# A change to a kernel

A Trainium2 kernel in Tile for eight cores. Each change is traced through the code before it is run; then its result is given, and at the end why.

## The inputs

From the reference program:

~~~python
D_MODEL = 1024
BATCH = 1
SEQ = 512
DEPTH = 2
CHUNK = 64
Q_BLOCK = 128
EPS = 1e-6
ML_HEADS = 4
ML_HD = 256
ML_W = ML_HEADS * ML_HD
ML_CONV = 4
GLA_HEADS = 4
GLA_DK = 64
GLA_DV = 128
GLA_WK = GLA_HEADS * GLA_DK
GLA_W = GLA_HEADS * GLA_DV
GLA_RANK = 16
GLA_TAU = 16.0
DSA_HEADS = 4
DSA_HD = 128
DSA_W = DSA_HEADS * DSA_HD
IDX_HEADS = 8
IDX_DIM = 64
TOPK_MAX = 256
REL_BUCKETS = 32
REL_MAX_DIST = 128
D_MIX = ML_W + GLA_W + DSA_W
COLUMN_LAYOUT = (
    ('ml_q', ML_W), ('ml_k', ML_W), ('ml_v', ML_W), ('ml_o', ML_W), ('ml_z', ML_W),
    ('ml_i', ML_HEADS), ('ml_f', ML_HEADS),
    ('gla_q', GLA_WK), ('gla_k', GLA_WK), ('gla_v', GLA_W), ('gla_a', GLA_RANK), ('gla_r', GLA_W),
    ('dsa_q', DSA_W), ('dsa_k', DSA_W), ('dsa_v', DSA_W), ('dsa_z', DSA_W),
    ('idx_q', IDX_HEADS * IDX_DIM), ('idx_k', IDX_DIM), ('idx_w', IDX_HEADS),
)
N_IN = sum(width for _, width in COLUMN_LAYOUT)
kernel_name = 'hybrid_mlstm_gla_dsa_block'
def setup_float32(seed: int = 0) -> dict:
    key = jax.random.key(0)
    ks = jax.random.split(key, 16)
    f32 = jnp.float32
    def nrm(k, shape, scale):
        return jax.random.normal(k, shape, f32) * scale
    x = nrm(ks[0], (BATCH, SEQ, D_MODEL), 1.0)
    norm_g = 1.0 + nrm(ks[1], (DEPTH, D_MODEL), 0.02)
    w_in = nrm(ks[2], (DEPTH, D_MODEL, N_IN), D_MODEL ** -0.5)
    ml_conv_w = nrm(ks[3], (DEPTH, ML_CONV, 2 * ML_W), ML_CONV ** -0.5)
    ml_conv_b = nrm(ks[4], (DEPTH, 2 * ML_W), 0.02)
    ml_b_i = nrm(ks[5], (DEPTH, ML_HEADS), 0.1)
    ml_b_f = jnp.linspace(3.0, 6.0, ML_HEADS, dtype=f32)[None, :] + nrm(ks[6], (DEPTH, ML_HEADS), 0.1)
    ml_norm_g = 1.0 + nrm(ks[7], (DEPTH, ML_W), 0.02)
    gla_w_a = nrm(ks[8], (DEPTH, GLA_RANK, GLA_WK), GLA_RANK ** -0.5)
    gla_b_a = nrm(ks[9], (DEPTH, GLA_WK), 0.02)
    gla_norm_g = 1.0 + nrm(ks[10], (DEPTH, GLA_W), 0.02)
    dsa_q_g = 1.0 + nrm(ks[11], (DEPTH, DSA_HD), 0.02)
    dsa_k_g = 1.0 + nrm(ks[12], (DEPTH, DSA_HD), 0.02)
    w_out = nrm(ks[13], (DEPTH, D_MIX, D_MODEL), D_MIX ** -0.5)
    rel_bias = nrm(ks[14], (REL_BUCKETS, DSA_HEADS), 0.2)
    return {'x': x, 'norm_g': norm_g, 'w_in': w_in, 'ml_conv_w': ml_conv_w, 'ml_conv_b': ml_conv_b,
            'ml_b_i': ml_b_i, 'ml_b_f': ml_b_f, 'ml_norm_g': ml_norm_g, 'gla_w_a': gla_w_a,
            'gla_b_a': gla_b_a, 'gla_norm_g': gla_norm_g, 'dsa_q_g': dsa_q_g, 'dsa_k_g': dsa_k_g,
            'w_out': w_out, 'rel_bias': rel_bias}
def setup_float32(seed=0):
    import zlib
    import numpy as np
    out = dict(_drawn_inputs(seed))
    spreads = {}
    factors = {'ml_conv_b': 7.647,
     'ml_b_i': 64.0,
     'ml_norm_g': 4.67,
     'gla_b_a': 8.0,
     'gla_norm_g': 7.009,
     'dsa_q_g': 8.0,
     'dsa_k_g': 8.0,
     'rel_bias': 19.316}
    for name, (base, spread) in spreads.items():
        noise = np.random.default_rng([zlib.crc32(name.encode()), seed]).standard_normal(out[name].shape)
        drawn = base * np.exp(spread * noise) if base else spread * noise
        out[name] = jnp.asarray(drawn.astype(out[name].dtype))
    for name, factor in factors.items():
        out[name] = (out[name] * factor).astype(out[name].dtype)
    return out
def setup_inputs():
    return {k: jnp.asarray(v).astype(jnp.bfloat16) for k, v in setup_float32(0).items()}
~~~

## The kernel

This version passes the check below. Parts that the changes do not touch are left out, as marked.

~~~python
import math
import numpy as np
import ml_dtypes
from concourse import mybir, bass
from concourse.libnrt import get_dma_mask_from_physical, logical_to_physical_core_id
ACT = mybir.ActivationFunctionType
ALU = mybir.AluOpType
AX = mybir.AxisListType
bf = mybir.dt.bfloat16
f32 = mybir.dt.float32
EPS = 1e-6
G8 = [list(range(8))]
# ... lines 13 to 24 left out
NR = 8
# ... lines 26 to 54 left out
def kernel(tc, ins, outs):
    nc = tc.nc
    V, S, P, T, SY = nc.vector, nc.scalar, nc.gpsimd, nc.tensor, nc.sync
    pid = nc.partition_id()
    hd = pid % 4
# ... lines 60 to 64 left out
    c_rev = nc.inline_tensor(np.ascontiguousarray(np.eye(128, dtype=b16)[::-1]), name="c_rev")
    c_tri = nc.inline_tensor(np.concatenate([tri, (1.0 - tri) * np.float32(1e30)], 1).astype(np.float32), name="c_tri")
    mid = (r <= 63).astype(np.float32)[:, None]
    c_trd = nc.inline_tensor(np.concatenate([tri - mid, mid, 1.0 - mid, np.ones((128, 1), np.float32)], 1).astype(np.float32), name="c_trd")
# ... lines 69 to 75 left out
    c_io = nc.inline_tensor(np.concatenate([np.tile(np.arange(8.0), (128, 1)), np.where(r < 64, -1 / 16, 1 / 16)[:, None], np.where(r < 64, np.log(0.125), 0.0)[:, None]], 1).astype(np.float32), name="c_io")
    with tc.sbuf_pool(name="sb", bufs=1) as sp, tc.psum_pool(name="ps", bufs=1) as pp, tc.tile_pool(name="dr", bufs=1, space=bass.MemoryType.DRAM) as dp:
# ... lines 78 to 86 left out
        def st(shape, dt=f32, name=None, **kw):
            return pools[-1].tile(list(shape), dt, name=name, **kw)
# ... lines 89 to 91 left out
        def local(fn, nm, *a):
            with tc.sbuf_pool(name=nm, bufs=1, reuse_waits="tile") as q:
                pools.append(q)
                fn(*a)
                pools.pop()
        xs = st([128, 4, 1024], bf, "xs", tag="big")
        xv = ins["x"][0].rearrange("(n p) d -> p n d", p=128)
        idb = st([128, 128], bf, "idb")
        S.dma_start(out=idb[:], in_=c_idb[:, :])
        for n in range(4):
            SY.dma_start(out=xs[:, n, :], in_=xv[:, n, :])
# ... lines 103 to 113 left out
        S.dma_start(out=g0[:], in_=ins["norm_g"][0].rearrange("(k p) -> p k", p=128))
        S.dma_start(out=ohs[:], in_=c_oh[:, bass.ds(384 - hd * 128, 640)])
        S.dma_start(out=rbs[:], in_=ins["rel_bias"][:, :])
# ... lines 117 to 120 left out
        trd = st([128, 131], f32, "trd")
# ... lines 122 to 129 left out
        onecol = st([128, 1], bf, "onecol")
        V.memset(onecol[:], 1.0)
# ... lines 132 to 134 left out
        wo = []
        ysA = st([128, 512], bf, "ysA")
        ysB = [st([128, 256], bf, f"ysB{a}") for a in range(2)]
        kvs = st([128, 1024], bf, "kvs")
        P.memset(kvs[:], 0.0)
        scr = dp.tile([2560], bf, name="scr")
        g0f = st([128, 8], f32, "g0f")
        def warm_pe(k, ps=None):
            if ps is None:
                ps = mm()
            for _ in range(k):
                T.matmul(ps[:], lhsT=wz[:, 0:128], rhs=wz[:], start=True, stop=True)
        def rsq(out, in_, n):
            P.tensor_scalar(out, in_, 1.0 / n, EPS, ALU.mult, ALU.add)
            P.tensor_tensor(out=out, in0=out, in1=mhalf[: out.shape[0], : out.shape[1]], op=ALU.pow)
        rs = st([128, 4], f32, "rs")
        hrs = st([128, 4], f32, "hrs")
        rs2 = st([128, 4], f32, "rs2")
        rsh = st([128, 4], f32, "rsh")
        rbc = st([128, 512], f32, "rbc")
        PE = mybir.EngineType.PE
        POOL = mybir.EngineType.Pool
        def rs_vec():
            V.tensor_scalar(hrs[:], rs[:], 0.5, None, ALU.mult)
            V.tensor_tensor(rs2[:], rs[:], rs[:], ALU.mult)
# ... lines 160 to 166 stand in the diff
            r2 = st([128, 2, 4], bf, "rs_hl")
            rb = st([128, 2, 4, 128], bf, "rb_hl")
            V.tensor_copy(r2[:, 0, :], rs[:])
            V.tensor_tensor(r2[:, 1, :], rs[:], r2[:, 0, :], ALU.subtract)
            V.tensor_copy(rb[:], r2[:].unsqueeze(3).to_broadcast([128, 2, 4, 128]))
            return rb
        def rs_spread(ps, rb):
            for n in range(4):
                for a in range(2):
                    T.matmul(ps[:, n * 128:(n + 1) * 128], lhsT=rb[:, a, n, :], rhs=idb[:], start=a == 0, stop=a == 1)
        bsb = st([4, 640], bf, "bsb")
        rev = st([128, 128], bf, "rev")
# ... lines 179 to 185 stand in the diff
        PRE.__enter__()
        wps = ac()
        warm_pe(5, wps)
        def sq(n):
            S.activation(sqj[:], xs[:, n, :], ACT.Square, accum_out=ss[:, n:n + 1])
        pts = [pp.tile([128, 2, 512], bf, name="xt", tag=tg, bufs=nb) for tg, nb in (("mm", 4),) * 4 + (("tp", 2),) * 2 + (("ac", 2),)]
        where = [(0, 0), (0, 1), (1, 0), (2, 0), (3, 0), (4, 0), (5, 0), (6, 0)]
        xt = [pts[a][:, b, :] for a, b in where]
        for n in range(4):
            for k in range(8):
                T.transpose(xt[k][:, n * 128:(n + 1) * 128], xs[:, n, k * 128:(k + 1) * 128], idb[:])
            if n < 3:
                warm_pe(2, wps)
        sq(0)
        sq(1)
        V.tensor_copy(g0f[:], g0[:])
        V.scalar_tensor_tensor(sqd[:], xs[:, 2, :], 1.0, xs[:, 2, :], ALU.mult, ALU.mult, accum_out=ss[:, 2:3])
# ... lines 203 to 211 stand in the diff
        P.memset(W[0][0:1, 0, 0:512], 0.0)
# ... lines 213 to 224 stand in the diff
        def ml_loads(l):
            def ld(nm):
                o, i = load(l, ML[nm], bass.ds(hd * 256 + OFF["ml_" + nm], 256), 256)
                SY.dma_start(out=o, in_=i)
            c = Ctx()
            for nm, col in (("dk", "dsa_k"), ("dv", "dsa_v")):
                o, i = load(l, ML[nm], bass.ds(hd * 128 + OFF[col], 128), 128)
                SY.dma_start(out=o, in_=i)
            c.cw = perm([128, 4, 4], bf, f"cw{l}")
            c.cb = perm([128, 4], bf, f"cb{l}")
            if l == 0:
                SY.dma_start(out=idf[:], in_=c_idf[:, :])
            for m in ("i", "f"):
                o, i = load(l, ML[m], bass.ds(hd + OFF["ml_" + m], 1), 1)
                SY.dma_start(out=o, in_=i)
            ld("z")
            for a in range(2):
                SY.dma_start(out=c.cb[:, 2 * a:2 * a + 2], in_=ins["ml_conv_b"][l][bass.ds(hd * 256 + a * 1024, 256)].rearrange("(d p) -> p d", p=128))
                for d in range(2):
                    SY.dma_start(out=c.cw[:, a * 2 + d, :], in_=ins["ml_conv_w"][l][:, bass.ds(hd * 256 + a * 1024 + d * 128, 128)].rearrange("j p -> p j"))
            c.bif = perm([128, 2], bf, f"bif{l}")
            SY.dma_start(out=c.bif[:, 0:1], in_=ins["ml_b_i"][l:l + 1, bass.ds(hd, 1)].partition_broadcast(128))
            SY.dma_start(out=c.bif[:, 1:2], in_=ins["ml_b_f"][l:l + 1, bass.ds(hd, 1)].partition_broadcast(128))
            ld("k")
            ld("q")
            for nm in ("v", "o"):
                ld(nm)
            c.g = perm([128, 2], bf, f"mlg{l}")
            SY.dma_start(out=c.g[:], in_=ins["ml_norm_g"][l][bass.ds(hd * 256, 256)].rearrange("(d p) -> p d", p=128))
            return c
        def gd_loads(l, c, part):
            def small(o, i):
                SY.dma_start(out=o, in_=i)
            def head(nm, col, n):
                o, i = load(l, GD[nm], bass.ds(hd * n + OFF[col], n), n)
                SY.dma_start(out=o, in_=i)
            if part == 0:
                c.wa = perm([17, 128], bf, f"wa{l}")
                c.small = perm([128, 4], bf, f"gsm{l}")
                c.ikk = sp.tile([128, 8, 128], bf, name=f"ikk{l}", tag=f"ikk{l}")
                o, i = load(l, GD["iw"], slice(OFF["idx_w"], OFF["idx_w"] + 8), 8)
                wv = ins["w_in"][l].rearrange("(k p) c -> p k c", p=128)[:, :, OFF["idx_k"]:OFF["idx_k"] + 64]
                for a in range(2):
                    SY.dma_start(out=c.ikk[:, :, a * 64:(a + 1) * 64], in_=wv)
                o2, i2 = load(l, GD["ga"], slice(OFF["gla_a"], OFF["gla_a"] + 16), 16)
                SY.dma_start(out=o2, in_=i2)
                SY.dma_start(out=o, in_=i)
                for a in range(2):
                    o, i = load(l, a * 256, slice(OFF["idx_q"] + a * 256, OFF["idx_q"] + a * 256 + 256), 256)
                    SY.dma_start(out=o, in_=i)
            elif part == 1:
                head("gv", "gla_v", 128)
                head("gr", "gla_r", 128)
            elif part == 2:
                head("gq", "gla_q", 64)
                head("gk", "gla_k", 64)
            elif part == 5:
                for a in range(2):
                    small(c.wa[0:16, a * 64:(a + 1) * 64], ins["gla_w_a"][l][:, bass.ds(hd * 64, 64)])
                    small(c.wa[16:17, a * 64:(a + 1) * 64], ins["gla_b_a"][l:l + 1, bass.ds(hd * 64, 64)])
            elif part == 6:
                small(c.small[:, 1:2], ins["gla_norm_g"][l][bass.ds(hd * 128, 128)].unsqueeze(1))
                small(c.small[:, 2:3], ins["dsa_q_g"][l].unsqueeze(1))
                small(c.small[:, 3:4], ins["dsa_k_g"][l].unsqueeze(1))
            else:
                nm = "q" if part == 3 else "z"
                o, i = load(l, GD["d" + nm], slice(OFF["dsa_" + nm], OFF["dsa_" + nm] + 512), 512)
                SY.dma_start(out=o, in_=i)
        def wo_loads(l):
            cs = bass.ds(pid * 128, 128)
            w = ins["w_out"][l]
            for a in range(2):
                SY.dma_start(out=wo[-1][:, 8 * a:8 * a + 8, :], in_=w[1024 * a:1024 * a + 1024, cs].rearrange("(k p) c -> p k c", p=128))
        def proj(c, w, ct):
# ... lines 299 to 304 left out
            c.pres[ct] = pre
        def ml1(l, c):
            w = W[l]
            c.pres = {}
# ... lines 309 to 318 left out
            for n in range(4):
# ... lines 320 to 322 left out
                S.activation(jk[:], ps[:, 0:128], ACT.Square, scale=rs[:, n:n + 1], accum_out=ssk[:, n:n + 1])
                S.activation(kf[:, n, :], ps[:, 0:128], ACT.Copy, scale=rs[:, n:n + 1])
                V.tensor_scalar(kvs[:, 512 + n * 128:640 + n * 128], ps[:, 128:256], rs[:, n:n + 1], None, ALU.mult)
# ... lines 326 to 330 left out
            def pb_(n):
# ... lines 332 to 336 left out
                S.activation(tz[:], pb[:, 0:256], ACT.Tanh, scale=hrs[:, n:n + 1])
                V.scalar_tensor_tensor(c.zz[:, n, :], tz[:], 1.0, pb[:, 0:256], ALU.add, ALU.mult)
            pr = ac()
            rs_spread(pr, rb)
            S.activation(rbc[:], pr[:], ACT.Copy)
# ... lines 342 to 347 left out
            S.activation(kvs[:, 0:512], pt[:], ACT.Copy)
            pb_(3)
        def ml2(l, c, send_a):
# ... lines 351 to 394 left out
            def pa_(n):
                pa = mm()
# ... lines 397 to 426 left out
            def gate2():
# ... lines 428 to 434 left out
                V.tensor_tensor(c.Md[:], Mb[:], mskf.unsqueeze(1).to_broadcast([128, 4, 128]), ALU.add)
# ... lines 436 to 438 left out
                V.tensor_reduce(Mc[:], mx[:], AX.X, ALU.add)
                V.tensor_tensor(Mc[:], Mc[:], Fs[:], ALU.add)
                c.fl = st([128, 4], f32, "fl")
                S.activation(c.fl[:], Mc[:], ACT.Exp, scale=-1.0)
# ... lines 443 to 460 left out
            with tc.manual_schedule(engines={mybir.EngineType.DVE, mybir.EngineType.Activation}):
                ml_tail(c, w, send_a)
        def ml_e(c):
            c.E = []
            for i in range(4):
                n = 512 - 128 * i
                E = st([128, n], f32, f"E{i}", tag=f"E{i}")
                S.activation(E[:, 0:128], c.Md[:, i, :], ACT.Exp, scale=-1.0, bias=c.a[:, i:i + 1])
                if i < 3:
                    S.activation(E[:, 128:], c.Mf[:, 128 * (i + 1):], ACT.Exp, scale=-1.0, bias=c.a[:, i:i + 1])
                c.E.append(E)
            c.Wt = []
        def ml_qk(c, i):
# ... lines 474 to 479 left out
            c.Wt.append(wt)
# ... lines 481 to 488 left out
        def ml_tail(c, w, send_a):
            w4, den, ssr, t2, yb, fl, nd = c.w4, c.den, c.ssr, c.t2, c.yb, c.fl, c.nd
            def pa_mm(pa, n, ks):
                for k in ks:
                    T.matmul(pa[:], lhsT=Xn(k, n), rhs=w[:, k, 512:1024], start=k == 0, stop=k == 7)
            def pa_ev(pa, n):
                S.activation(c.vt[:, n, 0:256], pa[:, 0:256], ACT.Copy, scale=rs[:, n:n + 1])
                S.activation(c.to[:, n, :], pa[:, 256:512], ACT.Tanh, scale=hrs[:, n:n + 1])
# ... lines 497 to 501 left out
            def gated(n, ps):
                V.tensor_copy(den[:, n:n + 1], ps[:, 256:257])
                V.scalar_tensor_tensor(w4[:, n, :], c.to[:, n, :], 1.0, ps[:, 0:256], ALU.add, ALU.mult)
                S.activation(c.junk[:], w4[:, n, :], ACT.Square, accum_out=ssr[:, n:n + 1])
# ... lines 506 to 511 left out
            def t2f(r):
                V.scalar_tensor_tensor(t2[:, r], ssr[:, r], 1.0 / 256.0, den[:, r], ALU.mult, ALU.add)
# ... lines 514 to 550 left out
            V.tensor_scalar(ysA[:, 256:512], pt[1][:], c.gf[:, 1:2], None, ALU.mult)
            ps3 = pv(3)
            S.activation(ysA[:, 0:256], pt[0][:], ACT.Copy, scale=c.gf[:, 0:1])
            send_a()
# ... lines 555 to 557 left out
            den_c(r1)
            t2f(r1)
            ybf(V, 2)
            ybf(V, 3)
            ndf(2)
            ndf(3)
            pt = out_mm(2)
            S.activation(ysB[0][:], pt[0][:], ACT.Copy, scale=c.gf[:, 0:1])
            V.tensor_scalar(ysB[1][:], pt[1][:], c.gf[:, 1:2], None, ALU.mult)
# ... lines 567 to 576 stand in the diff
            P.memset(iqT[:], 0.0)
            c.ro = keep([128, 2], f32, "ro")
            V.tensor_copy(c.ro[:, 0:1], rs[:, bass.ds(hd, 1)])
            V.tensor_copy(c.ro[:, 1:2], hrs[:, bass.ds(hd, 1)])
            c.epr = epr = keep([128, 1], f32, "epr")
            V.tensor_scalar(epr[:], c.ro[:, 0:1], c.ro[:, 0:1], 1.0 / EPS, ALU.mult, ALU.mult)
            V.reciprocal(epr[:], epr[:])
            ps = mm()
            for k in range(8):
                T.matmul(ps[:], lhsT=ikk[:, k, :], rhs=Xr(k), start=k == 0, stop=k == 7)
            c.ikT = ikT = keep([128, 512], bf, "ikT")
            V.tensor_copy(ikT[:], ps[:])
            c.rb = rs_bcast()
            pw = ac((128, 8))
            for k in range(8):
                T.matmul(pw[:], lhsT=c.xo[:, k, :], rhs=w[:, k, GD["iw"]:GD["iw"] + 8], start=k == 0, stop=k == 7)
            c.aiw = aiw = keep([128, 8], f32, "aiw")
            c.sgn = sgn = keep([128, 8], bf, "sgn")
            S.activation(aiw[:], pw[:], ACT.Abs)
            S.activation(sgn[:], pw[:], ACT.Sign)
            c.at = at = keep([128, 4, 16], bf, "at")
            pga = tpf((128, 64))
            for n in range(4):
                for k in range(8):
                    T.matmul(pga[:, n * 16:(n + 1) * 16], lhsT=Xn(k, n), rhs=w[:, k, GD["ga"]:GD["ga"] + 16], start=k == 0, stop=k == 7)
            for n in range(4):
                S.activation(at[:, n, :], pga[:, n * 16:(n + 1) * 16], ACT.Copy, scale=rs[:, n:n + 1])
            if l == 0:
                for a, b in ((0, 512), (512, 640)):
                    ps = (mm, ac)[a // 512]((4, b - a))
                    T.matmul(ps[:], lhsT=rbs[:], rhs=ohs[:, a:b], start=True, stop=True)
                    S.activation(bsb[:, a:b], ps[:], ACT.Copy)
        def bias_stores(part):
            if part == 0:
                SY.dma_start(out=scr[:].rearrange("(h k) -> h k", h=4), in_=bsb[:])
                return
            row = scr[:]
            for h in range(4):
                SY.dma_start(out=biasT[:, h, :], in_=bass.AP(row.tensor, row.offset + h * 640, [[1, 128], [1, 512]]))
        def bis(c, i, jf):
            s, cnt, xx, ux = c.s, c.cnt, c.xx, c.ux
            if i == 0:
                V.tensor_scalar(jf[:], s[:], 2.0 ** (NR - 1), 0.0, ALU.is_ge, ALU.add, accum_out=cnt[:, 0:1])
                V.tensor_scalar(xx[:, 1:2], cnt[:, 0:1], 127.5, 0.5, ALU.is_ge, ALU.add)
            else:
                V.scalar_tensor_tensor(jf[:], s[:], 2.0 ** (i - NR), xx[:, i:i + 1].to_broadcast([128, 512]), ALU.mult, ALU.is_ge, accum_out=cnt[:, i:i + 1])
                V.tensor_scalar(ux[:, i:i + 1], xx[:, i:i + 1], 2.0, 0.5 if i < NR - 1 else 1.0, ALU.mult, ALU.subtract)
                V.scalar_tensor_tensor(xx[:, i + 1:i + 2], cnt[:, i:i + 1], 127.5, ux[:, i:i + 1], ALU.is_ge, ALU.add)
        CUT = 8
        def gd2(l, c):
# ... lines 627 to 630 left out
            for q2 in range(2):
                ps = mm((128, 256))
                for q in range(2):
                    for k in range(8):
                        o = GD["iq"] + (q2 * 2 + q) * 128
                        T.matmul(ps[:, q * 128:(q + 1) * 128], lhsT=w[:, k, o:o + 128], rhs=c.xo[:, k, :], start=k == 0, stop=k == 7)
                pv2 = ps[:].rearrange("p (a b) -> p a b", a=2)
                S.activation(iqT[0:64, 4 * q2:4 * q2 + 4:2, :], pv2[0:64], ACT.Copy)
                S.activation(iqT[64:128, 4 * q2 + 1:4 * q2 + 4:2, :], pv2[64:128], ACT.Copy)
            rhs_ = {}
            def score(h):
# ... lines 642 to 644 left out
                if h % 2 == 0:
                    S.activation(rh[:], ps[:], ACT.Relu, scale=aiw[:, h:h + 1])
# ... lines 647 to 656 left out
            S.activation(aT[0:16, :], pat[0:16, :], ACT.Copy)
# ... lines 658 to 661 left out
            for h in range(8):
# ... lines 663 to 669 left out
                if h == 1:
# ... lines 671 to 673 left out
                    S.activation(e1[:], e1[:], ACT.Exp, scale=-1.0)
                if h == 3:
                    S.activation(la[:], pg[:], ACT.Relu, scale=-1.0)
# ... lines 677 to 681 left out
            P.tensor_tensor(out=sn[:], in0=sm[:], in1=admT[:, 0:512], op=ALU.add)
            V.tensor_scalar(q[:, 1:2], q[:, 0:1], rowc[:, 0:1], None, ALU.mult)
            c.jf = jf = keep([128, 512], bf, "jf")
            V.scalar_tensor_tensor(jf[:], sm[:], q[:, 1:2], zer[:].to_broadcast([128, 512]), ALU.add, ALU.max, accum_out=q[:, 2:3])
# ... lines 686 to 689 left out
            V.scalar_tensor_tensor(q[:, 5:6], q[:, 4:5], rowc[:, 2:3], q[:, 1:2], ALU.mult, ALU.add)
            V.reciprocal(q[:, 7:8], q[:, 6:7])
            V.tensor_scalar(s[:], sn[:], q[:, 5:6], q[:, 7:8], ALU.add, ALU.mult)
            if l == 0:
                gd_loads(0, c, 4)
                bias_stores(1)
            c.uu = uu = keep([128, 512], f32, "uu")
            P.tensor_scalar(uu[:], s[:], -1.0, 2.0 ** NR + 1.0, ALU.mult, ALU.add)
# ... lines 698 to 727 left out
            pq = mm()
# ... lines 729 to 778 left out
            sps = tpf()
# ... lines 780 to 784 left out
            for n in (1, 2):
                P.tensor_tensor(out=sft[:], in0=Sf[:, n - 1, :], in1=pe_[0:64, 1, n:n + 1].to_broadcast([64, 128]), op=ALU.mult)
                P.tensor_tensor(out=Sf[:, n, :], in0=Sf[:, n, :], in1=sft[:], op=ALU.add)
            S.activation(c.tr[:, 2, :], v2[:, 128:256], ACT.Tanh, scale=hrs[:, 2:3])
            S.activation(c.rr[:, 2, :], v2[:, 128:256], ACT.Copy)
            vr_out(3, v3)
            P.tensor_tensor(out=c.tr[:], in0=c.tr[:], in1=c.rr[:], op=ALU.mult)
            P.tensor_tensor(out=c.rr[:], in0=c.rr[:], in1=c.tr[:], op=ALU.add)
            for i in range(1, CUT):
                bis(c, i, jf)
        def gd3(l, c, kvr):
            s, uu, gv, rr, tr, smf, qkB, A, Sf = c.s, c.uu, c.gv, c.rr, c.tr, c.smf, c.qkB, c.A, c.Sf
            L = []
            def logits(h):
                ps = mm()
                L.append(ps)
                T.matmul(ps[:], lhsT=c.qT[:, h, :], rhs=kvr[:, h, 0:512], start=True, stop=False)
                T.matmul(ps[:], lhsT=rev[:], rhs=biasT[:, h, :], start=False, stop=False)
# ... lines 803 to 808 left out
            base = c.xx[:, NR:NR + 1]
            V.tensor_scalar(jf[:], s[:], base, 0.0, ALU.is_ge, ALU.add, accum_out=cc8[:, 0:1])
            V.scalar_tensor_tensor(ju[:], s[:], base, uu[:], ALU.is_ge, ALU.mult)
# ... lines 812 to 814 left out
            S.activation(Sb[:].rearrange("p a b -> p (a b)"), Sf[:].rearrange("p a b -> p (a b)"), ACT.Copy)
# ... lines 816 to 820 left out
            V.scalar_tensor_tensor(j8[:], io8[:, 0:8], cc8[:, 2:3], m8[:], ALU.is_equal, ALU.mult, accum_out=cc8[:, 3:4])
# ... lines 822 to 845 left out
            def zp(ks):
                for k in ks:
                    T.matmul(pz[:], lhsT=c.xo[:, k, :], rhs=W[l][:, k, GD["dz"]:GD["dz"] + 512], start=k == 0, stop=k == 7)
            zp(range(3))
            pts = {}
            def mx(h):
                V.tensor_reduce(nmx[:, h:h + 1], L[h][:], AX.X, ALU.max, negate=True)
# ... lines 853 to 860 left out
            def pv(h):
                if h % 2 == 0:
                    po.append(mm((128, 256)))
                for n in range(4):
                    T.matmul(po[h // 2][:, (h % 2) * 128:(h % 2) * 128 + 128], lhsT=PT[h][:, n * 128:(n + 1) * 128], rhs=kvr[:, h, 512 + n * 128:640 + n * 128], start=n == 0, stop=n == 3)
# ... lines 866 to 873 left out
            for n in range(4):
                S.activation(jg[:], o[:, n * 128:(n + 1) * 128], ACT.Square, scale=rs[:, n:n + 1], accum_out=sso[:, n:n + 1])
# ... lines 876 to 887 left out
            S.activation(tzd[:], pz[:], ACT.Tanh, scale=c.ro[:, 1:2])
# ... lines 889 to 893 left out
            S.activation(ysA[:], ptg[:], ACT.Copy, scale=smf[:, 1:2])
            V.scalar_tensor_tensor(zd[:], tzd[:], 1.0, pz[:], ALU.add, ALU.mult)
            c.fns = (trp, pv, cfs, cpt, ydh, yd)
        def gd4(l, c, kvr, send):
            trp, pv, cfs, cpt, ydh, yd = c.fns
            def half(a):
                ptz = pp.tile([128, 256], bf, name="ptz", tag="mm", bufs=4)
                for h in (0, 1):
                    T.transpose(ptz[:, h * 128:(h + 1) * 128], yd[:, 2 * a + h, :], idb[:])
                S.activation(ysB[a][:], ptz[:], ACT.Copy)
                send(a)
            trp(2)
            pv(1)
            cfs(0, 4)
            cpt(2)
            ydh(0)
            ydh(1)
            trp(3)
            pv(2)
            cpt(3)
            half(0)
            pv(3)
            ydh(2)
            ydh(3)
            half(1)
        admT = st([128, 1024], bf, "admT")
# ... lines 920 to 931 stand in the diff
                SY.dma_start(out=rowc[:], in_=c_row[bass.ds(hd * 128, 128), :])
            else:
                SY.dma_start(out=trm[:], in_=c_tri[:, :])
                SY.dma_start(out=gown[:], in_=ins["norm_g"][1][bass.ds(pid * 128, 128)].unsqueeze(1))
        gate = st([128, 2], bf, "gate")
        def after(dst):
# ... lines 938 to 1029 stand in the diff
                    for n in range(2):
                        T.matmul(ph[q][:, n * 128:(n + 1) * 128], lhsT=xsl[:, 2 * q + n, :], rhs=idb[:], start=False, stop=False)
# ... lines 1032 to 1074 stand in the diff
                    for a in range(2):
                        T.matmul(pq[n][:], lhsT=x1[:, a, sl], rhs=idb[:], start=a == 0, stop=False)
                warm_pe(4, ac())
# ... lines 1078 to 1116 stand in the diff
~~~

## The check

Each version is built for the chip and then run in the instruction-level simulator with its race detector on. The run must end, and the outputs must be finite and agree with the reference within bounds. A version can fail by a data race, a semaphore race, a deadlock, NaN or inf, wrong values, a read of memory that it has not written, or a refusal by the build. The simulator fills memory that was never written with NaN and refuses most reads of bytes that still belong to an earlier tile. Tile gives a tile its slot at its first write; tiles of one tag take their slots in the order in which the code first writes them, while other ready work may be reordered; a deadlock over slots is found when the kernel is built.

## Change 1, to the kernel above

~~~diff
--- before.py
+++ after.py
@@ -160,7 +160,7 @@
             V.tensor_scalar(rsh[:], rs2[:], 0.5, None, ALU.mult)
         def rs_small(l):
             if l == 1:
-                V.tensor_reduce(ss[:], rxx_[1][:, :, :].rearrange("p r (a t) -> p t r a", a=2), AX.XY, ALU.add)
+                V.tensor_reduce(ss[:], rss[:, :, :].rearrange("p r (a t) -> p t r a", a=2), AX.XY, ALU.add)
                 rsq(rs[:], ss[:], 1024.0)
                 rs_vec()
         def rs_bcast():
@@ -179,7 +179,7 @@
         ss = st([128, 4], f32, "ss")
         sqj = st([128, 1024], bf, "sqj", tag="snd")
         sqd = st([128, 1024], bf, "sqd", tag="x1")
-        xg0 = st([128, 8, 512], bf, "xg0", tag="X")
+        rxx = st([128, 2, 8, 256], bf, "rxx")
         region = tc.manual_schedule(engines={POOL, PE, mybir.EngineType.SP})
         region.__enter__()
         PRE = tc.manual_schedule(engines={mybir.EngineType.DVE, mybir.EngineType.Activation})
@@ -203,9 +203,9 @@
         sq(3)
         for k in range(8):
             if k in (2, 4, 6):
-                S.activation(xg0[:, k, :], xt[k], ACT.Copy, scale=g0f[:, k:k + 1])
+                S.activation(rxx[:, :, k, :], xt[k].rearrange("p (a t) -> p a t", a=2), ACT.Copy, scale=g0f[:, k:k + 1])
             else:
-                V.tensor_scalar(xg0[:, k, :], xt[k], g0f[:, k:k + 1], None, ALU.mult)
+                V.tensor_scalar(rxx[:, :, k, :], xt[k].rearrange("p (a t) -> p a t", a=2), g0f[:, k:k + 1], None, ALU.mult)
         warm_pe(6, wps)
         xsl = st([128, 4, 128], bf, "xsl")
         P.tensor_copy(xsl[:], xs[:, :, bass.ds(pid * 128, 128)])
@@ -213,12 +213,11 @@
         rsq(rs[:], ss[:], 1024.0)
         rs_vec()
         PRE.__exit__(None, None, None)
-        rxx_ = []
         hq, hr = hd // 2, hd % 2
         def Xr(k):
-            return rxx_[0][:, :, k, :] if rxx_ else xg0[:, k, :]
+            return rxx[:, :, k, :]
         def Xn(k, n):
-            return rxx_[0][:, n // 2, k, (n % 2) * 128:(n % 2) * 128 + 128] if rxx_ else xg0[:, k, n * 128:(n + 1) * 128]
+            return rxx[:, n // 2, k, (n % 2) * 128:(n % 2) * 128 + 128]
         def load(l, dst, src, n):
             wv = ins["w_in"][l].rearrange("(k p) c -> p k c", p=128)
             return W[l][:, :, dst:dst + n], wv[:, :, src]
@@ -567,10 +566,7 @@
         def gd1(l, c):
             w = W[l]
             c.xo = keep([128, 8, 128], bf, "xo")
-            if l == 0:
-                V.tensor_copy(c.xo[:], xg0[:, :, bass.ds(hd * 128, 128)])
-            else:
-                V.tensor_copy(c.xo[:], rxx_[0][:, bass.ds(hq, 1), :, bass.ds(hr * 128, 128)].rearrange("p a k t -> p (a k) t"))
+            V.tensor_copy(c.xo[:], rxx[:, bass.ds(hq, 1), :, bass.ds(hr * 128, 128)].rearrange("p a k t -> p (a k) t"))
             rs_small(l)
             ikk = c.ikk
             c.iqT = iqT = keep([128, 8, 128], bf, "iqT")
@@ -920,12 +916,6 @@
         rowc = st([128, 4], f32, "rowc")
         io8 = st([128, 10], f32, "io8")
         x1 = st([128, 2, 512], bf, "x1", tag="x1")
-        def gather(dst, src, body=None):
-            with tc.collective(replica_groups=G8, shared_outs=[dst[:]], sems=1) as cc:
-                inc = cc.remote_dma_broadcast_einops(dst[:], src, remote_sem=cc.sems[0], repeat="R p f -> S p R f")
-                if body is not None:
-                    body()
-                cc.wait_inc(cc.sems[0], inc, acquire=[dst[:]])
         def const_loads(a):
             if a == 0:
                 SY.dma_start(out=admT[:], in_=c_adm[bass.ds(hd * 128, 128), :])
@@ -938,92 +928,68 @@
             SY.dma_start(out=gate[0:1, 0:1], in_=dst[0:1, 0, 0:1])
         ctx = [[None, Ctx()], [None, Ctx()]]
         GE = {mybir.EngineType.DVE, mybir.EngineType.Activation}
-        for l in range(2):
-            c = ctx[l][1]
-            wo.append(st([128, 16, 128], bf, f"wo{l}", tag="wo"))
-            kvr = st([128, 8, 1024], bf, "kvr", tag="big")
-            yA = st([128, 8, 512], bf, "yA", tag="yA")
-            yB = [st([128, 8, 256], bf, f"yB{a}", tag=f"yB{a}") for a in range(2)]
-            with tc.collective(replica_groups=G8, shared_outs=[kvr[:], yA[:], yB[0][:], yB[1][:]], sems=4) as cc:
-                def send(i):
-                    dst, src = ((kvr, kvs), (yA, ysA), (yB[0], ysB[0]), (yB[1], ysB[1]))[i]
-                    return cc.remote_dma_broadcast_einops(dst[:], src[:], remote_sem=cc.sems[i], repeat="R p f -> S p R f")
-                def recv(i):
-                    cc.wait_inc(cc.sems[i], incs[i], acquire=[(kvr, yA, yB[0], yB[1])[i][:]])
-                incs = [0] * 4
-                def ml_arm():
-                    m = ctx[l][0]
-                    ml1(l, m)
-                    incs[0] = send(0)
-                    def send_a():
-                        incs[1] = send(1)
-                    ml2(l, m, send_a)
-                    incs[2] = send(2)
-                    incs[3] = send(3)
-                    warm_pe((12, 8)[l])
-                    if l == 0:
-                        SY.dma_start(out=gate[0:1, 0:1], in_=m.pres[2][0:1, 0:1])
-                        ctx[1][0] = ml_loads(1)
-                    else:
-                        after(rxx_[0][:, 1])
-                    wo_loads(l)
-                    recv(0)
-                def gd_arm():
-                    if l == 0:
-                        incs[0] = send(0)
-                    gd1(l, c)
-                    if l == 1:
-                        incs[0] = send(0)
-                    if l == 0:
-                        gd_loads(0, c, 3)
-                        bias_stores(0)
-                        SY.dma_start(out=rev[:], in_=c_rev[:, :])
-                        const_loads(1)
-                        gd_loads(0, c, 6)
-                    gd2(l, c)
-                    recv(0)
-                    if l == 0:
-                        wo_loads(0)
-                        after(kvr)
-                        for part in (0, 5, 6):
-                            gd_loads(1, ctx[1][1], part)
-                    gd3(l, c, kvr)
-                    incs[1] = send(1)
-                    def send_b(a):
-                        incs[2 + a] = send(2 + a)
-                    gd4(l, c, kvr, send_b)
-                    warm_pe((8, 8)[l])
-                with tc.If(pid < 4) as cond:
-                    if l == 0:
-                        ctx[0][0] = ml_loads(0)
-                        const_loads(1)
-                    local(ml_arm, f"ml_{l}")
-                with cond.Else():
-                    if l == 0:
-                        gd_loads(0, c, 0)
-                        gd_loads(0, c, 5)
-                        const_loads(0)
-                        SY.dma_start(out=io8[:], in_=c_io[:, :])
-                        SY.dma_start(out=trd[:], in_=c_trd[:, :])
-                        gd_loads(0, c, 2)
-                        gd_loads(0, c, 1)
-                    else:
-                        after(rxx_[0][:, 1])
-                        for part in (2, 1, 3, 4):
-                            gd_loads(1, c, part)
-                        wo_loads(1)
-                    with tc.manual_schedule(engines=GE):
-                        local(gd_arm, f"gd_{l}")
-                recv(1)
-                recv(2)
-                recv(3)
-            if l == 0:
+        snd = st([128, 512], bf, "snd", tag="snd")
+        sns = st([128, 8], bf, "sns")
+        sqx = st([128, 512], bf, "sqx")
+        ob = st([128, 512], bf, "ob")
+        rss = st([128, 8, 8], bf, "rss")
+        wot = st([128, 16, 128], bf, "wot")
+        wo.append(wot)
+        kvr = st([128, 8, 1024], bf, "kvr", tag="big")
+        yA = st([128, 8, 512], bf, "yA")
+        yB = [st([128, 8, 256], bf, f"yB{a}") for a in range(2)]
+        incs = [0] * 4
+        with tc.collective(replica_groups=G8, shared_outs=[kvr[:], yA[:], yB[0][:], yB[1][:], rxx[:], rss[:]], sems=15) as cc:
+            def send(l, i):
+                dst, src = ((kvr, kvs), (yA, ysA), (yB[0], ysB[0]), (yB[1], ysB[1]))[i]
+                return cc.remote_dma_broadcast_einops(dst[:], src[:], remote_sem=cc.sems[4 * l + i], repeat="R p f -> S p R f")
+            def recv(l, i):
+                cc.wait_inc(cc.sems[4 * l + i], incs[i], acquire=[(kvr, yA, yB[0], yB[1])[i][:]])
+            def ml_arm(l):
+                m = ctx[l][0]
+                ml1(l, m)
+                incs[0] = send(l, 0)
+                def send_a():
+                    incs[1] = send(l, 1)
+                ml2(l, m, send_a)
+                incs[2] = send(l, 2)
+                incs[3] = send(l, 3)
+                warm_pe((12, 8)[l])
+                if l == 0:
+                    SY.dma_start(out=gate[0:1, 0:1], in_=m.pres[2][0:1, 0:1])
+                    ctx[1][0] = ml_loads(1)
+                else:
+                    after(rxx[:, 1])
+                wo_loads(l)
+                recv(l, 0)
+            def gd_arm(l):
+                c = ctx[l][1]
+                if l == 0:
+                    incs[0] = send(l, 0)
+                gd1(l, c)
+                if l == 1:
+                    incs[0] = send(l, 0)
+                if l == 0:
+                    gd_loads(0, c, 3)
+                    bias_stores(0)
+                    SY.dma_start(out=rev[:], in_=c_rev[:, :])
+                    const_loads(1)
+                    gd_loads(0, c, 6)
+                gd2(l, c)
+                recv(l, 0)
+                if l == 0:
+                    wo_loads(0)
+                    after(kvr)
+                    for part in (0, 5, 6):
+                        gd_loads(1, ctx[1][1], part)
+                gd3(l, c, kvr)
+                incs[1] = send(l, 1)
+                def send_b(a):
+                    incs[2 + a] = send(l, 2 + a)
+                gd4(l, c, kvr, send_b)
+                warm_pe((8, 8)[l])
+            def exchange():
                 V.tensor_copy(gownf[:], gown[:])
-            if l == 0:
-                rxx = st([128, 2, 8, 256], bf, "rxx", tag="X")
-                rss = st([128, 8, 8], bf, "rss")
-                cx = tc.collective(replica_groups=G8, shared_outs=[rxx[:], rss[:]], sems=3)
-                cc = cx.__enter__()
                 ph = [mm((128, 256)) for _ in range(2)]
                 for q in range(2):
                     T.matmul(ph[q][:], lhsT=zerb[:, 0:128], rhs=onesb[:, 0:256], start=True, stop=False)
@@ -1032,43 +998,37 @@
                 warm_pe(4)
                 for q in range(2):
                     for h in range(4):
-                        T.matmul(ph[q][:], lhsT=wo[0][:, 8 + h, :], rhs=yA[:, 4 + h, q * 256:(q + 1) * 256], start=False, stop=False)
+                        T.matmul(ph[q][:], lhsT=wot[:, 8 + h, :], rhs=yA[:, 4 + h, q * 256:(q + 1) * 256], start=False, stop=False)
                         if q == 0:
                             for d in range(2):
-                                T.matmul(ph[0][:], lhsT=wo[0][:, 2 * h + d, :], rhs=yA[:, h, d * 256:(d + 1) * 256], start=False, stop=False)
+                                T.matmul(ph[0][:], lhsT=wot[:, 2 * h + d, :], rhs=yA[:, h, d * 256:(d + 1) * 256], start=False, stop=False)
                 warm_pe(2)
-                snd = st([128, 512], bf, "snd", tag="snd")
-                sns = st([128, 8], bf, "sns")
-                sq = st([128, 512], bf, "sq", tag="sq")
                 for p in range(2):
                     for q in range(2):
                         if q == 1:
                             for h in range(4):
-                                T.matmul(ph[1][:], lhsT=wo[0][:, 2 * h + p, :], rhs=yB[p][:, h, :], start=False, stop=False)
+                                T.matmul(ph[1][:], lhsT=wot[:, 2 * h + p, :], rhs=yB[p][:, h, :], start=False, stop=False)
                         for h in (0, 1):
-                            T.matmul(ph[q][:], lhsT=wo[0][:, 12 + 2 * p + h, :], rhs=yB[p][:, 4 + 2 * q:6 + 2 * q, h * 128:(h + 1) * 128], start=False, stop=p == 1 and h == 1)
+                            T.matmul(ph[q][:], lhsT=wot[:, 12 + 2 * p + h, :], rhs=yB[p][:, 4 + 2 * q:6 + 2 * q, h * 128:(h + 1) * 128], start=False, stop=p == 1 and h == 1)
                 for q in range(2):
                     V.tensor_scalar(snd[:, q * 256:(q + 1) * 256], ph[q][:], gownf[:], None, ALU.mult)
-                    S.activation(sq[:, q * 256:(q + 1) * 256], ph[q][:], ACT.Square)
-                ix = [cc.remote_dma_broadcast_einops(rxx[:, q], snd[:, q * 256:(q + 1) * 256], remote_sem=cc.sems[q], repeat="R p f -> S p R f") for q in range(2)]
+                    S.activation(sqx[:, q * 256:(q + 1) * 256], ph[q][:], ACT.Square)
+                ix = [cc.remote_dma_broadcast_einops(rxx[:, q], snd[:, q * 256:(q + 1) * 256], remote_sem=cc.sems[8 + q], repeat="R p f -> S p R f") for q in range(2)]
                 sps = ac((128, 4))
                 for n in range(4):
-                    T.matmul(sps[:, n:n + 1], lhsT=sq[:, n * 128:(n + 1) * 128], rhs=onecol[:], start=True, stop=True)
+                    T.matmul(sps[:, n:n + 1], lhsT=sqx[:, n * 128:(n + 1) * 128], rhs=onecol[:], start=True, stop=True)
                 V.tensor_copy(sns[:, 0:4], sps[:])
                 V.tensor_tensor(sns[:, 4:8], sps[:], sns[:, 0:4], ALU.subtract)
-                ix.append(cc.remote_dma_broadcast_einops(rss[:], sns[:], remote_sem=cc.sems[2], repeat="R p f -> S p R f"))
+                ix.append(cc.remote_dma_broadcast_einops(rss[:], sns[:], remote_sem=cc.sems[10], repeat="R p f -> S p R f"))
                 for q in range(2):
                     S.activation(x1[:, 0, q * 256:(q + 1) * 256], ph[q][:], ACT.Copy)
                 for q in range(2):
                     V.tensor_tensor(x1[:, 1, q * 256:(q + 1) * 256], ph[q][:], x1[:, 0, q * 256:(q + 1) * 256], ALU.subtract)
                 warm_pe(13)
                 for q in range(2):
-                    cc.wait_inc(cc.sems[q], ix[q], acquire=[rxx[:, q]])
-                cc.wait_inc(cc.sems[2], ix[2], acquire=[rss[:]])
-                cx.__exit__(None, None, None)
-                rxx_.append(rxx)
-                rxx_.append(rss)
-            else:
+                    cc.wait_inc(cc.sems[8 + q], ix[q], acquire=[rxx[:, q]])
+                cc.wait_inc(cc.sems[10], ix[2], acquire=[rss[:]])
+            def final():
                 pq = [mm((128, 128)) for _ in range(4)]
                 for n in range(4):
                     sl = slice(n * 128, (n + 1) * 128)
@@ -1078,39 +1038,67 @@
                 for n in range(4):
                     sl = slice(n * 128, (n + 1) * 128)
                     for h in range(4):
-                        T.matmul(pq[n][:], lhsT=yA[:, 4 + h, sl], rhs=wo[1][:, 8 + h, :], start=False, stop=False)
+                        T.matmul(pq[n][:], lhsT=yA[:, 4 + h, sl], rhs=wot[:, 8 + h, :], start=False, stop=False)
                         if n < 2:
                             for d in range(2):
-                                T.matmul(pq[n][:], lhsT=yA[:, h, d * 256 + n * 128:d * 256 + n * 128 + 128], rhs=wo[1][:, 2 * h + d, :], start=False, stop=False)
-                ob = st([128, 512], bf, "ob", tag="ob")
-                fo = rxx_[0]
-                with tc.collective(replica_groups=G8, shared_outs=[fo[:]], sems=4) as cc:
-                    for p in range(2):
+                                T.matmul(pq[n][:], lhsT=yA[:, h, d * 256 + n * 128:d * 256 + n * 128 + 128], rhs=wot[:, 2 * h + d, :], start=False, stop=False)
+                for p in range(2):
+                    for n in range(4):
+                        if n >= 2:
+                            for h in range(4):
+                                T.matmul(pq[n][:], lhsT=yB[p][:, h, (n - 2) * 128:(n - 1) * 128], rhs=wot[:, 2 * h + p, :], start=False, stop=False)
+                        for h in (0, 1):
+                            T.matmul(pq[n][:], lhsT=yB[p][:, 4 + n, h * 128:(h + 1) * 128], rhs=wot[:, 12 + 2 * p + h, :], start=False, stop=p == 1 and h == 1)
+                        if p == 1:
+                            V.tensor_copy(ob[:, n * 128:(n + 1) * 128], pq[n][:])
+                for arm in tc.SwitchCoreId([POOL], n=128):
+                    base = arm.logical - arm.logical % 8
+                    phys = [logical_to_physical_core_id(base + k) for k in range(8)]
+                    me = arm.logical % 8
+                    mask = get_dma_mask_from_physical(phys[me], phys[0])
+                    for n in range(4):
+                        cc.remote_dma(
+                            rxx[:, n // 2, (n % 2) * 4 + me // 2, (me % 2) * 128:(me % 2) * 128 + 128], ob[:, n * 128:(n + 1) * 128],
+                            remote_sem=cc.sems[11 + n], pid=phys[0] % 8, routing_id=arm.pa.rid, dma_engine_mask=mask,
+                        )
+                    if me == 0:
+                        total = sum(get_dma_mask_from_physical(p, phys[0]).bit_count() for p in phys)
                         for n in range(4):
-                            if n >= 2:
-                                for h in range(4):
-                                    T.matmul(pq[n][:], lhsT=yB[p][:, h, (n - 2) * 128:(n - 1) * 128], rhs=wo[1][:, 2 * h + p, :], start=False, stop=False)
-                            for h in (0, 1):
-                                T.matmul(pq[n][:], lhsT=yB[p][:, 4 + n, h * 128:(h + 1) * 128], rhs=wo[1][:, 12 + 2 * p + h, :], start=False, stop=p == 1 and h == 1)
-                            if p == 1:
-                                V.tensor_copy(ob[:, n * 128:(n + 1) * 128], pq[n][:])
-                    for arm in tc.SwitchCoreId([POOL], n=128):
-                        base = arm.logical - arm.logical % 8
-                        phys = [logical_to_physical_core_id(base + k) for k in range(8)]
-                        me = arm.logical % 8
-                        mask = get_dma_mask_from_physical(phys[me], phys[0])
-                        for n in range(4):
-                            cc.remote_dma(
-                                fo[:, n // 2, (n % 2) * 4 + me // 2, (me % 2) * 128:(me % 2) * 128 + 128], ob[:, n * 128:(n + 1) * 128],
-                                remote_sem=cc.sems[n], pid=phys[0] % 8, routing_id=arm.pa.rid, dma_engine_mask=mask,
-                            )
-                        if me == 0:
-                            total = sum(get_dma_mask_from_physical(p, phys[0]).bit_count() for p in phys)
-                            for n in range(4):
-                                cc.wait_inc(cc.sems[n], total, acquire=[fo[:, n // 2, (n % 2) * 4:(n % 2) * 4 + 4]])
+                            cc.wait_inc(cc.sems[11 + n], total, acquire=[rxx[:, n // 2, (n % 2) * 4:(n % 2) * 4 + 4]])
                 for n in range(4):
                     (SY if n % 2 == 0 else S).dma_start(
                         out=outs[0][0, n * 128:(n + 1) * 128, :],
-                        in_=fo[:, n // 2, (n % 2) * 4:(n % 2) * 4 + 4, :].rearrange("p r c -> p (r c)"),
+                        in_=rxx[:, n // 2, (n % 2) * 4:(n % 2) * 4 + 4, :].rearrange("p r c -> p (r c)"),
                     )
+            def run(ml):
+                c = ctx[0][1]
+                if ml:
+                    ctx[0][0] = ml_loads(0)
+                    const_loads(1)
+                else:
+                    gd_loads(0, c, 0)
+                    gd_loads(0, c, 5)
+                    const_loads(0)
+                    SY.dma_start(out=io8[:], in_=c_io[:, :])
+                    SY.dma_start(out=trd[:], in_=c_trd[:, :])
+                    gd_loads(0, c, 2)
+                    gd_loads(0, c, 1)
+                for l in range(2):
+                    if l == 1 and not ml:
+                        after(rxx[:, 1])
+                        for part in (2, 1, 3, 4):
+                            gd_loads(1, ctx[1][1], part)
+                        wo_loads(1)
+                    if ml:
+                        local(ml_arm, f"ml_{l}", l)
+                    else:
+                        with tc.manual_schedule(engines=GE):
+                            local(gd_arm, f"gd_{l}", l)
+                    for i in (1, 2, 3):
+                        recv(l, i)
+                    (exchange, final)[l]()
+            with tc.If(pid < 4) as cond:
+                run(True)
+            with cond.Else():
+                run(False)
         region.__exit__(None, None, None)
~~~

### Trace

1. The hunks in order.
   - `rs_small` reads `rss` instead of `rxx_[1]`.
   - `xg0` (tag `X`) becomes a standing `rxx` [128,2,8,256], 8 KiB per partition, written by the layer-0 scaling. `Xr`, `Xn` and `c.xo` index it for both layers.
   - `gather` goes.
   - The per-layer collective on `kvr`, `yA`, `yB`, the exchange collective on `rxx`, `rss` and the final one on `fo` become one collective with 15 semaphores. `wo0/wo1` become `wot`, and `kvr`, `yA`, `yB` become single tiles.
   - `exchange` and `final` move into both arms of a single `tc.If`.

2. Shapes of the new first write. `xt[k]` is [128,512], and `rearrange("p (a t) -> p a t", a=2)` gives [128,2,256], as does `rxx[:, :, k, :]`. For k=0 and k=7 VectorE reads PSUM and writes SBUF; for k=2,4,6 ScalarE does. Token n=3 sits at `rxx[:, 1, k, 128:256]`, which is column 384 of the old layout. For hd=3, hq=1 and hr=1, so `xo` takes the same columns. The mapping is right and the operands are legal.

3. Writers of the new names. `rss` is filled by the broadcast of `sns` on sem 10 and acquired before `rs_small(1)`. `sns`, `snd` and `ob` are written before their sends, and `sqx` before the matmuls that read it. `wot` is filled by `wo_loads(l)`, since `wo[-1]` is `wot`. Layer 1's load into `wot` follows the exchange matmuls in program order on the same tile, so that write-after-read is a tracked local one. No unwritten read appears. Space hardly moves: `rxx` replaces an 8 KiB slot of the same size.

4. Semaphores. `4*l+i` gives 0..3 and 4..7, the exchange uses 8, 9, 10 and the final uses 11..14. That is 15 distinct semaphores, each with one phase of increments. `incs[i]` is overwritten in layer 1 only after layer 0's `recv` has been traced, and `run(False)` sets each entry again before its own `recv`. No wait can be met by the other layer's increments.

5. Removed blocks. The old layer-1 collective named a fresh `kvr`, `yA` and `yB` under the old tags. The exchange collective named `rxx` in the slot of `xg0`, and the final named `fo`. Each entry came after the earlier use of those bytes, the point at which a core could tell its peers that they were free. The new code has one entry, before layer 0. Every later reuse must therefore be ordered by the data messages alone.

6. Can an exchange write reach a peer's `rxx` while layer 0 still reads it? Core i sends `snd` after `recv(0,1..3)` from all eight cores. Core j's last send follows its projections: on an ML core the `Xn` matmuls feed the heads whose result is `ysB[1]`. On a GD core `xo`, `ikT` and `pga` are read in `gd1`, ahead of `half(1)` on TensorE, and the Trainium skill's TensorE page has matmuls start and complete in program order. `c.xo` itself is consumed on the way to `yd`. Closed by `recv(l, i)` over 1, 2, 3.

7. Does layer 1's `yA` or `yB` write overtake exchange reads? A layer-1 projection on core i needs `rxx` halves 0 and 1 from all cores, so it needs every core's `ph[1]` to be complete. That includes the reads of `yB[1]`. Closed by `wait_inc` on sems 8 and 9.

8. Does core j's TensorE still read `kvr` when layer 1's `send(1, 0)` lands? Its last read is `pv(3)`, which feeds `ydh(2)`, `ydh(3)`, `half(1)`, `send(0,3)`, its own exchange and then everyone's layer 1. The compute reads of `kvr` are ordered.

9. One reader of `kvr` is not a compute read. In layer 0 the GD arm runs `after(kvr)`, that is `SY.dma_start(out=gate[0:1, 0:1], in_=dst[0:1, 0, 0:1])`. It reads partition 0, slot R=0, column 0 of the local `kvr`. Layer 1's broadcast from core 0 writes `kvr[:, 0, :]` on every core, which includes that element. What orders this DMA's read before that write?

10. Follow the gate DMA on core 4. It is issued on SY after `recv(0,0)`. `wo_loads(0)` is issued ahead of it, so the exchange matmuls' wait for `wot` does not cover it. Behind it come `gd_loads(1, ..., 0)`, `5` and `6`, thirteen loads whose first consumers are in layer 1 on this core. `gd3` reads `kvr`, `rev`, `biasT` and layer-0 weights, all loaded earlier. No printed compute instruction between the gate and core 4's exchange sends reads `gate` or waits on its completion. The next writer of `gate` is `after(rxx[:, 1])` in layer 1, after the exchange.

11. The remote side: core 0 issues `send(1, 0)` after `ml1(1, m)`, which needs core 4's `snd` messages. The chain from core 4 is PE, DVE/ACT, Pool and remote DMA; the gate's completion is not in it. The Trainium skill's DMA page says nothing orders DMAs across the 16 engines, and that the ordering an author has is the completion semaphore. Here no participant in the chain observes that semaphore. `recv(1,0)` with `acquire=[kvr]` can make core 4 itself wait for the gate, but that stands on the receiving side and does not hold core 0's write back.

12. Before the change, the layer-1 `kvr` was a new tile under tag `big` and named in a new collective. Its slot followed the release of the old `kvr`, which includes the gate's read. That edge went with the removed block. In time the gap is large, because a one-element DMA is followed by the whole of `gd3`, `gd4` and the exchange; a checker that looks only at overlap in time would not notice it.

13. The same pattern at the end: in layer 1, `after(rxx[:, 1])` on core 0 reads `rxx[0,1,0,0]`, and `final` on core 0 with n=2, me=0 writes `rxx[:, 1, 0, 0:128]`. This write comes from the same core, so local tracking of the destination may order it; the printed lines do not show whether it does.

14. Sources of the sends: `kvs` and `ysA` are rewritten in layer 1. Layer 1 starts after all cores' exchange messages, which follow their `recv(0, 0..3)`, so the data had landed everywhere. Closed.

15. `SwitchCoreId` now sits in both arms. The `me == 0` wait is reached only by core 0, in the ML arm, and the remote writers in both arms use the same sems 11..14. The total over eight cores is unchanged, so no hang follows.

16. Weighing: values, shapes, counts and compute ordering hold. The one access left without an edge on the printed lines is the layer-0 gate DMA's read of `kvr[0,0,0]` on cores 4 to 7 against core 0's layer-1 broadcast. It is unordered on every schedule, though far apart in time. The forecast is a data race report, with a pass possible if the detector or an unseen part of the collective supplies the edge.

Verdict before the run: it fails with a data race (chance of passing: 44 in 100).

### Result

The version failed with a data race.

~~~text
concourse.bass_interp.WorkerRaceCondition: Worker process crashed during simulation: 1 (exit code 1), 2 (exit code 1), 3 (exit code 1), 4 (exit code 1), 5 (exit code 1), 6 (exit code 1)
Worker 1 raised bass_rust.RaceCondition: Multi-core race on kvr_260: prior op issued by core 6, current op issued by core 6 (detected on core 0)
WRITE(kvr_260) without proper synchronization with prior op WRITE(kvr_260) that updates collective_0_88 to 8, but this WRITE only waited on collective_0_88 >= 0.
Prior Instruction I-2011 :  PL RemoteDMABroadcastHostgenTriggerAnt out=[dt.bfloat16@kvr_260_set:[[8192, 128], [1, 8192]]] in=[dt.bfloat16@kvs_151_set:[[1024, 128], [1, 1024]]] contiguous_bytes=2048 remote_sem=101 remote_sem_name=collective_0_88 local_sem_update=SyncUpdate(sync_type='semaphore', id=129, ant_name='DMAHOSTGEN1_88', update_mode='sem-add-imm', update_value=16, update_reg=None) src_stride_d=0 src_stride_i=262144 src_stride_j=0 dst_stride_s=2048 dst_stride_i=262144 dst_stride_j=0 dim_i=128 dim_j=1 dst_shared=False cce=0 cce_dtype=0 replica_group_size=8 port_peer_only=False  layer=tim [cut]
Current Instruction I-2778 :  PL RemoteDMABroadcastHostgenTriggerAnt wait:S[DMAHW1_88]>=96 out=[dt.bfloat16@kvr_260_set:[[8192, 128], [1, 8192]]] in=[dt.bfloat16@kvs_151_set:[[1024, 128], [1, 1024]]] contiguous_bytes=2048 remote_sem=105 remote_sem_name=collective_4_88 local_sem_update=SyncUpdate(sync_type='semaphore', id=128, ant_name='DMAHOSTGEN0_88', update_mode='sem-add-imm', update_value=16, update_reg=None) src_stride_d=0 src_stride_i=262144 src_stride_j=0 dst_stride_s=2048 dst_stride_i=262144 dst_stride_j=0 dim_i=128 dim_j=1 dst_shared=False cce=0 cce_dtype=0 replica_group_size=8 port_pe [cut]
Prior Instruction Traceback:
File "kernel.py", line 1103, in kernel
run(False)
File "kernel.py", line 1096, in run
local(gd_arm, f"gd_{l}", l)
File "kernel.py", line 95, in local
fn(*a)
~~~

## Trying a fix

The message names two writes by core 6 into core 0's `kvr`: layer 0's, counted on collective_0, and layer 1's, on collective_4. Core 6 knows only count 0 of the former. On core 0, `recv(l, 0)` merely declares the count, and no printed ML access then touches `kvr`, so its exchange messages do not carry that arrival. One shared `kvr` and one collective removed the fresh entry that separated the layers. Every core must make its exchange follow both that arrival and, on GD cores, the `gate` DMA's read of `kvr`, the similar gap of steps 9 to 11. A DVE addition reading `kvr` and `gate` into `snd`, overwritten by the real value, supplies both through data dependences. A bare read of `kvr` would leave the gate open.

~~~diff
--- before.py
+++ after.py
@@ -1011,4 +1011,5 @@
                         for h in (0, 1):
                             T.matmul(ph[q][:], lhsT=wot[:, 12 + 2 * p + h, :], rhs=yB[p][:, 4 + 2 * q:6 + 2 * q, h * 128:(h + 1) * 128], start=False, stop=p == 1 and h == 1)
+                V.tensor_tensor(snd[0:1, 0:1], kvr[0:1, 0, 0:1], gate[0:1, 0:1], ALU.add)
                 for q in range(2):
                     V.tensor_scalar(snd[:, q * 256:(q + 1) * 256], ph[q][:], gownf[:], None, ALU.mult)
~~~

The addition waits for all of collective_0 and for the gate DMA. The q=0 write to `snd` follows it, and Pool then issues all three exchange broadcasts in order, so layer 1's `kvr` writes inherit both edges. Space and semaphore counts stay the same, and the temporary element never leaves the core. The risk is a second race hidden by this one, likely around the final reuse of `rxx`, where the former collective entry also disappeared. Chance of passing: 69 in 100.

The patched version failed with a data race.

~~~text
concourse.bass_interp.WorkerRaceCondition: Worker process crashed during simulation: 1 (exit code 1)
Worker 1 raised bass_rust.RaceCondition: Multi-core race on rxx_165: prior op issued by core 0, current op issued by core 0 (detected on core 0)
WRITE(rxx_165) without proper synchronization with prior op READ(rxx_165) that updates DMAHW2_88 to 144, but this WRITE only waited on DMAHW2_88 >= 128. The prior op is SDMA packets on HWDGE queue of SP (qSPDynamicHW) engines 0 (#46 on engine 0).
Prior Instruction I-1312 :  SP DMACopy wait:S[DVE_88]>=112 out=[dt.bfloat16@gate_253_set:[[2, 1], [1, 1]]] in=[dt.bfloat16@rxx_165_set+2048:[[4096, 1], [1, 1]]] queue=qSPDynamicHW mode=Copy oob_is_err=True cce_op=AluOpType.bypass single_packet=False ant_dge_precooked=False  update:S[DMAHW2_88]+=16 layer=timed_kernel
[cut]
~~~

### A second try, on top of the first

The first fault is gone and another, which it hid, now shows. The prior instruction is an SP DMA on core 0 that reads `rxx` at offset 2048 into `gate`: with 8*256 elements per half, that is `after(rxx[:, 1])`. The current instruction is cut, but the only printed later write by core 0 there is the n=2, me=0 transfer in `final`, as step 13 supposed. It knew DMAHW2 only to 128; the gate read completes at 144. Change 1 removed the last collective's entry, leaving that completion outside the transfer's dependences. It must precede the send. Copying `gate` into column 256 of `ob`, before the real n=2 value overwrites it, supplies that edge. Other cores read their own `rxx`, which `final` does not write.

~~~diff
--- before.py
+++ after.py
@@ -1031,4 +1031,5 @@
                 cc.wait_inc(cc.sems[10], ix[2], acquire=[rss[:]])
             def final():
+                V.tensor_copy(ob[0:1, 256:257], gate[0:1, 0:1])
                 pq = [mm((128, 128)) for _ in range(4)]
                 for n in range(4):
~~~

The copy waits for the gate DMA, the n=2 copy into `ob` overwrites it and so follows it, and the send waits for that value. Count 144 is then known before the write to `rxx`. The temporary element sits inside columns 256 to 383, all rewritten before sending, and no tile or semaphore is added. The remaining risk is another reuse that a left-out line reads, or a value fault the races hid. Chance of passing: 80 in 100.

The patched version passed the check.

The pass confirms that the two additions close both reported races; it does not test the layer-0 gate read of `kvr` alone, and the patched version was not run on a chip. The patch cures with real order and keeps the merge. It also orders more than is needed: the exchange waits for `gate` on cores 0 to 3 too, where the layer-0 gate reads `m.pres[2]` and not `kvr`, and `final` waits for `gate` on all cores, though core 0 alone needs it. In `ml_arm`, layer 1's gate could instead read `m.pres[2]`, which would take away that read of `rxx`.

## Why change 1 failed

The first fault rests on a settled tool fact: `cc.wait_inc` executes nothing by default, and later accesses of the `acquire=` buffers wait. In the printed lines `exchange` itself waits through its reads of `yA` and `yB`, and neither vouches for `kvr`.

The second rests on a rule of the Trainium skill's DMA page: the order that an author has after a DMA is its completion semaphore. The end of a gate's read must therefore be waited for by something that the overwriting send follows.

Before the change a new collective stood between each buffer's uses, and its entry likely gave both edges.

On a chip only the checker objects, since no printed line on an ML core reads `kvr`, so which write lands last there reaches no output (not run).

The trace in hindsight. The forecast of a data race was right, but for the first message by a wrong cause: steps 9 to 12 blamed the gate's read of `kvr`, and the message names two writes.

Step 14 is false: exchange messages "follow their `recv(0, 0..3)`, so the data had landed everywhere". On cores 0 to 3 `recv(0, 0)` holds nothing before them.

Step 16 is false: "The one access left without an edge" overlooks both reported races. Step 13 had named the second and left it open; the weighing then dropped it.

Step 8 tested `kvr` reads alone. Steps 5 and 12 guess at what collective entry did; step 11's `recv(1,0)` remark is also a guess.

No run reported the layer-0 gate's read of `kvr`. The patched version orders it, because its addition reads `gate` before the exchange messages leave.

To carry over. When per-layer collectives are merged and a broadcast buffer is reused, check on every receiving core, including those that never read the buffer, that something executed waits for the first landing before that core sends the message that releases the second. Check the same for each DMA that reads the buffer only as a gate, even where the core's own send overwrites it.
